# A change to a kernel

A Trainium2 kernel in Tile for eight cores. Each change is traced through the code before it is run; then its result is given, and at the end why.

## The inputs

From the reference program:

~~~python
D_MODEL = 1024
BATCH = 1
SEQ = 512
DEPTH = 1
D_PLE = 256
EPS = 1e-6
GLA_HEADS = 4
GLA_DK = 64
GLA_DV = 128
GLA_LOWRANK = 16
GLA_TAU = 16.0
GLA_CHUNK = 64
GLA_QK = GLA_HEADS * GLA_DK
GLA_V = GLA_HEADS * GLA_DV
CONV_WIDTH = D_MODEL // 2
CONV_K = 3
D_MIX = GLA_V + CONV_WIDTH
IN_SPLIT_SIZES = (GLA_QK, GLA_QK, GLA_V, GLA_V, GLA_LOWRANK, CONV_WIDTH, CONV_WIDTH, CONV_WIDTH)
D_IN = sum(IN_SPLIT_SIZES)
IN_SPLIT_POINTS = tuple(int(c) for c in np.cumsum(IN_SPLIT_SIZES)[:-1])
N_GROUPS = 4
EXPERTS_PER_GROUP = 4
N_EXPERTS = N_GROUPS * EXPERTS_PER_GROUP
TOP_K = 2
D_EXPERT = D_MODEL // 2
kernel_name = "hymba_gla_shortconv_hiermoe_ple"
_drawn_inputs = setup_float32
def setup_float32(seed: int = 0) -> dict:
    key = jax.random.key(0)
    ks = jax.random.split(key, 24)
    f32 = jnp.float32
    def nrm(k, shape, scale):
        return jax.random.normal(k, shape, f32) * scale
    def gain(k, shape):
        return 1.0 + 0.02 * jax.random.normal(k, shape, f32)
    L = DEPTH
    return {
        "x": nrm(ks[0], (BATCH, SEQ, D_MODEL), 1.0),
        "p": nrm(ks[1], (DEPTH, BATCH, SEQ, D_PLE), 1.0),
        "g_mix": gain(ks[2], (L, D_MODEL)),
        "w_in": nrm(ks[3], (L, D_MODEL, D_IN), D_MODEL ** -0.5),
        "w_gla_gate": nrm(ks[4], (L, GLA_LOWRANK, GLA_QK), GLA_LOWRANK ** -0.5),
        "b_gla_gate": nrm(ks[5], (L, GLA_QK), 0.1),
        "g_gla_out": gain(ks[6], (L, GLA_DV)),
        "w_conv": nrm(ks[7], (L, CONV_K, CONV_WIDTH), CONV_K ** -0.5),
        "w_out": nrm(ks[8], (L, D_MIX, D_MODEL), D_MIX ** -0.5),
        "g_moe": gain(ks[9], (L, D_MODEL)),
        "w_group": nrm(ks[10], (L, D_MODEL, N_GROUPS), D_MODEL ** -0.5),
        "b_group": nrm(ks[11], (L, N_GROUPS), 0.01),
        "w_router": nrm(ks[12], (L, D_MODEL, N_EXPERTS), D_MODEL ** -0.5),
        "b_router": nrm(ks[13], (L, N_EXPERTS), 0.01),
        "w_exp_gate": nrm(ks[14], (L, N_EXPERTS, D_MODEL, D_EXPERT), D_MODEL ** -0.5),
        "w_exp_up": nrm(ks[15], (L, N_EXPERTS, D_MODEL, D_EXPERT), D_MODEL ** -0.5),
        "w_exp_down": nrm(ks[16], (L, N_EXPERTS, D_EXPERT, D_MODEL), D_EXPERT ** -0.5),
        "g_ple": gain(ks[17], (L, D_MODEL)),
        "w_ple_gate": nrm(ks[18], (L, D_MODEL, D_MODEL), D_MODEL ** -0.5),
        "w_ple_proj": nrm(ks[19], (L, D_PLE, D_MODEL), D_PLE ** -0.5),
        "g_final": gain(ks[20], (D_MODEL,)),
    }
def setup_float32(seed=0):
    import zlib
    import numpy as np
    out = dict(_drawn_inputs(seed))
    spreads = {}
    factors = {'b_gla_gate': 2.73,
     'g_gla_out': 5.081,
     'g_moe': 3.58,
     'b_group': 4.377,
     'b_router': 8.0,
     'g_ple': 8.0,
     'g_final': 2.952}
    for name, (base, spread) in spreads.items():
        noise = np.random.default_rng([zlib.crc32(name.encode()), seed]).standard_normal(out[name].shape)
        drawn = base * np.exp(spread * noise) if base else spread * noise
        out[name] = __import__('jax').numpy.asarray(drawn.astype(out[name].dtype))
    for name, factor in factors.items():
        out[name] = (out[name] * factor).astype(out[name].dtype)
    return out
def setup_inputs():
    return {k: jnp.asarray(v).astype(jnp.bfloat16) for k, v in setup_float32(0).items()}
~~~

## The kernel

This version passes the check below. Parts that the changes do not touch are left out, as marked.

~~~python
import math
from concourse import bass, mybir
F32 = mybir.dt.float32
BF16 = mybir.dt.bfloat16
I32 = mybir.dt.int32
ALU = mybir.AluOpType
ACT = mybir.ActivationFunctionType
AX = mybir.AxisListType
GROUPS = [list(range(8))]
EPS = 1e-6
CAP = 128
def input_shard_spec():
    eight = ("core_a", "core_b", "hbm")
    return {
        "w_exp_gate": (None, eight, None, None),
        "w_exp_up": (None, eight, None, None),
        "w_exp_down": (None, eight, None, None),
    }
def kernel(tc, ins, outs):
    nc = tc.nc
    V, S, G, T, SP = nc.vector, nc.scalar, nc.gpsimd, nc.tensor, nc.sync
    out = outs[0][0]
    with tc.sbuf_pool(name="sb", bufs=1) as sb, tc.sbuf_pool(name="wk", bufs=2) as wk, \
            tc.psum_pool(name="pt", bufs=2) as pt, tc.psum_pool(name="pm", bufs=4) as pm, \
            tc.psum_pool(name="ps", bufs=1) as psm, tc.psum_pool(name="pw", bufs=1) as pw:
        shared = {"hall": "t8a", "allf": "t8a", "wcub": "t8b", "ob": "t8b", "hh": "t4a", "xg": "t4a",
                  "hl": "t4b", "yy": "t4b"}
        def tile(shape, dt, name):
            return sb.tile(shape, dt, name=name, tag=shared.get(name, name))
        def mmt(dt=F32, cols=512):
            return pm.tile([128, cols], dt, name="mm", tag="mm")
        def mst(dt=F32, cols=512):
            return psm.tile([128, cols], dt, name="ms", tag="ms")
        def after(ins_, before, why="order"):
            tc.add_manual_dep(ins_.ins, before.ins.name, NOSYNC, reason=why)
        def trt(dt=BF16, cols=1024):
            return pt.tile([128, cols], dt, name="tr", tag="tr")
        NOSYNC = mybir.DependencyInfo(mybir.DependencyClass.NoSync, mybir.DependencyReason.DATA)
# ... lines 39 to 44 left out
        scrap = pw.tile([128, 512], F32, name="scrap")
        def warm(n, after=None):
            for _ in range(n):
                w = T.matmul(scrap[:], lhsT=ones[:], rhs=hot[:], start=True, stop=True)
                if after is not None:
                    tc.add_manual_dep(w.ins, after.ins.name, NOSYNC, reason="in the wait behind this one")
            return w
        with tc.high_priority():
            spid = SP.partition_id()
            vpid = V.partition_id()
        S.preload_act_table_set("natural_log_exp_and_others")
        w0 = warm(4)
        x_dram = ins["x"][0]
        w_in = ins["w_in"][0].rearrange("(k p) f -> p k f", p=128)
        rows = tile([24, 128], BF16, "rows")
        rows2 = tile([5, 128], BF16, "rows2")
        S.dma_start(out=rows[0:8, :], in_=ins["g_mix"][0].rearrange("(k p) -> k p", p=128))
        S.dma_start(out=wa[:, :, 0:16], in_=w_in[:, :, 1536:1552])
        S.dma_start(out=rows[8:16, :], in_=ins["g_moe"][0].rearrange("(k p) -> k p", p=128))
        S.dma_start(out=rows[16:24, :], in_=ins["g_ple"][0].rearrange("(k p) -> k p", p=128))
        head_s = SP.snap(spid // 2, min_val=0, max_val=3)
        half_s = SP.snap(spid % 2, min_val=0, max_val=1)
        xt = tile([128, 2, 1024], BF16, "xt")
# ... lines 68 to 71 left out
        wcub = tile([128, 3, 8, 128], BF16, "wcub")
        wgate = tile([16, 64], BF16, "wgate")
# ... lines 74 to 87 left out
        xown = tile([128, 512], BF16, "xown")
# ... lines 89 to 91 left out
        gated = {}
        def load(event, dst, src):
            gated.setdefault(event, []).append(SP.dma_start(out=dst, in_=src))
        def fire(event, ins_):
            for d in gated.pop(event, ()):
                tc.add_manual_dep(d.ins, ins_.ins.name,
                                  mybir.DependencyInfo(mybir.DependencyClass.Sync, mybir.DependencyReason.DATA),
                                  reason="keep the DMA queues free for the exchange")
        wout = tile([128, 8, 1024], BF16, "wout")
        wo_src = ins["w_out"][0].rearrange("(k p) f -> p k f", p=128)
        gfin = tile([128, 512], BF16, "gfin")
# ... lines 103 to 106 left out
        wpg = tile([128, 8, 1024], BF16, "wpg")
# ... lines 108 to 138 left out
        idb = tile([128, 128], BF16, "idb")
        G.affine_select(out=idb[:], in_=ones[:], pattern=[[-1, 128]], compare_op=ALU.is_equal,
                        fill=0.0, base=0, channel_multiplier=1)
        idf = tile([128, 128], F32, "idf")
# ... lines 143 to 147 left out
        spread = tile([16, 4, 32], BF16, "spread")
        G.tensor_copy(spread[:], idb[0:16, 0:32].unsqueeze(1).broadcast_to([16, 4, 32]))
        causal = tile([128, 128], BF16, "causal")
        G.affine_select(out=causal[:], in_=ones[:], pattern=[[1, 128]], compare_op=ALU.is_ge,
                        fill=0.0, base=0, channel_multiplier=-1)
# ... lines 153 to 160 left out
        strict = tile([128, 128], BF16, "strict")
        G.affine_select(out=strict[:], in_=ones[:], pattern=[[1, 128]], compare_op=ALU.is_gt,
                        fill=0.0, base=0, channel_multiplier=-1)
        iota = tile([128, 128], F32, "iota")
        G.iota(iota[:], pattern=[[1, 128]], base=0, channel_multiplier=0,
               allow_small_or_imprecise_dtypes=True)
        eps_o = tile([128, 1], F32, "eps_o")
        G.memset(eps_o[:], 128 * EPS)
        eps_d = tile([128, 1], F32, "eps_d")
        G.memset(eps_d[:], 1024 * EPS)
        def rsqrt(dst, src, eps):
            V.tensor_scalar(dst, src, eps, None, ALU.add)
            G.tensor_tensor(dst, dst, mhalf[:, 0:dst.shape[1]], ALU.pow)
        def rsqrt_act(dst, src, eps):
            S.activation(dst, src, ACT.Ln, bias=eps[:])
            return S.activation(dst, dst, ACT.Exp, scale=-0.5)
        cps = mst(BF16, 1024)
        one = T.transpose(cps[:, 0:24], rows[:], idb[0:24, 0:24])
        after(one, w0)
        w0 = warm(5, one)
        cols = tile([128, 29], F32, "cols")
        V.tensor_copy(cols[:, 0:24], cps[:, 0:24])
        gmix, gmoe, gple = cols[:, 0:8], cols[:, 8:16], cols[:, 16:24]
        wcv, bz = cols[:, 24:27], cols[:, 27:28]
        gout = tile([128, 1], F32, "gout")
        rt = tile([128, 2], F32, "rt")
        sq0 = wk.tile([128, 1024], BF16, name="sq")
        S.activation(sq0[:], xt[:, 0], ACT.Square, accum_out=rt[:, 0:1])
        sq1 = wk.tile([128, 1024], BF16, name="sq")
        V.scalar_tensor_tensor(sq1[:], xt[:, 1], 1.0, xt[:, 1], ALU.mult, ALU.mult, accum_out=rt[:, 1:2])
        hh = tile([128, 8, 258], BF16, "hh")
        hl = tile([128, 8, 258], BF16, "hl")
        tpv = []
        for q in range(2):
            tpv.append(trt()[:].rearrange("p (k t) -> p k t", k=4))
            for k in range(4):
                for m in range(2):
                    one = T.transpose(tpv[q][:, k, m * 128:(m + 1) * 128],
                                xt[:, m, (q * 4 + k) * 128:(q * 4 + k + 1) * 128], idb[:])
                    if k == 0:
                        after(one, w0)
        order = [q * 4 + k for k in range(4) for q in range(2)]
        for kk in order:
            S.activation(hh[:, kk, 2:258], tpv[kk // 4][:, kk % 4], ACT.Copy, scale=gmix[:, kk:kk + 1])
            last_lo = V.scalar_tensor_tensor(hl[:, kk, 2:258], tpv[kk // 4][:, kk % 4], gmix[:, kk:kk + 1], hh[:, kk, 2:258],
                                   ALU.mult, ALU.subtract)
        hx = (hh, hl)
        tph = mst(BF16, 1024)
        T.transpose(tph[:, 0:16], xh[:], idb[0:16, 0:16])
        xhf = tile([128, 2, 8], F32, "xhf")
        one = V.tensor_copy(xhf[:], tph[:, 0:16].rearrange("p (t k) -> p t k", t=2))
        xhq = tile([128, 2, 8], F32, "xhq")
        G.tensor_tensor(xhq[:], xhf[:], xhf[:], ALU.mult)
        G.tensor_tensor(xhf[:], xhf[:], gmix.unsqueeze(1).broadcast_to([128, 2, 8]), ALU.mult)
        G.tensor_copy(hh[:, :, 0:2].rearrange("p k t -> p t k"), xhf[:])
        G.tensor_tensor(hl[:, :, 0:2].rearrange("p k t -> p t k"), xhf[:],
                        hh[:, :, 0:2].rearrange("p k t -> p t k"), ALU.subtract)
        after(V.tensor_scalar(rt[:], rt[:], 1024 * EPS, None, ALU.add), last_lo)
        G.tensor_tensor(rt[:], rt[:], mhalf[:], ALU.pow)
        V.tensor_scalar(rt[:], rt[:], 32.0, None, ALU.mult)
        dg = tile([128, 2, 128], F32, "dg")
        prb = mst()
        for m in range(2):
            V.tensor_scalar(dg[:, m], idf[:], rt[:, m:m + 1], None, ALU.mult)
            T.matmul(prb[:, m * 128:(m + 1) * 128], lhsT=onesq[:], rhs=dg[:, m], start=True, stop=True)
        rB = tile([128, 258], F32, "rB")
        S.copy(rB[:, 2:258], prb[:, 0:256])
        pa, pkq = mmt(), mmt()
        pc = [mmt(), mmt()]
        def step(t, i, kk, parts):
            first, last = t == 0 and i == 0, t == 1 and i == 7
            if "a" in parts:
                g = kk // 2
                T.matmul(pa[g * 32:(g + 1) * 32, 0:256], lhsT=wa[:, kk], rhs=hx[t][:, kk, 2:258],
                         start=(t == 0 and kk % 2 == 0), stop=(t == 1 and kk % 2 == 1), tile_position=(0, g * 32))
            if "k" in parts:
                T.matmul(pkq[:, 0:256], lhsT=wkq[:, kk], rhs=hx[t][:, kk, 2:258], start=first, stop=last)
            for n, part in enumerate("cu"):
                if part in parts:
                    T.matmul(pc[n][:, 0:258], lhsT=wcub[:, n, kk], rhs=hx[t][:, kk, 0:258], start=first, stop=last)
# ... lines 241 to 246 left out
        for i, kk in enumerate(order):
            step(0, i, kk, "u")
        for t in range(2):
            for i, kk in enumerate(order):
                step(t, i, kk, "a")
        for i, kk in enumerate(order):
            step(1, i, kk, "k")
        aT = tile([128, 256], F32, "aT")
        V.tensor_tensor(aT[:], pa[:, 0:256], rB[:, 2:258], ALU.mult)
        tpr = mst(BF16, 1024)
        T.transpose(tpr[:, 0:5], rows2[:], idb[0:5, 0:5])
        V.tensor_copy(cols[:, 24:29], tpr[:, 0:5])
        V.tensor_scalar(gout[:], cols[:, 28:29], math.sqrt(128.0), None, ALU.mult)
        prh = mst()
        T.matmul(prh[:, 0:16], lhsT=onesq[:], rhs=xhq[:].rearrange("p t k -> p (t k)"), start=True, stop=True)
        rh2 = tile([128, 2], F32, "rh2")
        V.tensor_reduce(out=rh2[:], in_=prh[:, 0:16].rearrange("p (t k) -> p t k", t=2), axis=AX.X, op=ALU.add)
        rsqrt(rh2[:], rh2[:], 1024 * EPS)
        V.tensor_scalar(rB[:, 0:2], rh2[:], 32.0, hm[:], ALU.mult, ALU.mult)
        pwg = mst()
        T.matmul(pwg[:, 0:128], lhsT=spread[:].rearrange("a c k -> a (c k)"),
                 rhs=wgate[:].unsqueeze(1).broadcast_to([16, 2, 64]), start=True, stop=True)
        wgf = tile([128, 128], F32, "wgf")
        V.tensor_copy(wgf[:], pwg[:, 0:128])
        for i, kk in enumerate(order):
            step(1, i, kk, "cu")
        pz = trt(F32, 512)
        T.matmul(pz[:, 0:256], lhsT=wgf[:], rhs=aT[:], start=True, stop=True)
        kq = tile([128, 4, 64], F32, "kq")
        V.tensor_tensor(kq[:].rearrange("p n t -> p (n t)"), pkq[:, 0:256], rB[:, 2:258], ALU.mult)
        pb = mmt()
        n = 0
        for t in range(2):
            for k in range(8):
                T.matmul(pb[:, 0:256], lhsT=wcub[:, 2, k], rhs=hx[t][:, k, 2:258], start=(n == 0), stop=(n == 15))
                n += 1
        pc.append(pb)
# ... lines 284 to 323 left out
        ryc = tile([128, 8, 2, 32], BF16, "ryc")
        ryg = tile([128, 8, 2, 32], BF16, "ryg")
        with tc.collective(replica_groups=GROUPS, shared_outs=[every[:], ryc[:], ryg[:]], sems=3) as cc:
# ... lines 327 to 341 left out
            inc = cc.remote_dma_broadcast_einops(
                ryc[:], yc[:].rearrange("p c (s i) -> p c s i", i=32), remote_sem=cc.sems[1],
                rearrange="R p c S i -> S p R c i")
            cc.wait_inc(cc.sems[1], inc, acquire=[ryc[:]])
            vg = tile([128, 2, 256], F32, "vg")
            v, gg = vg[:, :, 0:128], vg[:, :, 128:256]
# ... lines 348 to 388 left out
            cc.wait_inc(cc.sems[0], inc, acquire=[every[:]])
            po = [mmt() for m in range(2)]
            for m in range(2):
                one = T.matmul(po[m][:, 0:128], lhsT=sT[:, m], rhs=v[:, m], start=True, stop=False)
                after(one, pu_last)
            one = T.matmul(po[1][:, 0:128], lhsT=q2[:].rearrange("p n t -> p (n t)"), rhs=u0[:], start=False, stop=False)
            px = mmt()
            def outproj(g, ry, n):
                rya = ry[:].rearrange("p (a b) c i -> p a b c i", b=2)
                for c in range(2):
                    for a in range(4):
                        for h in range(2):
                            for b in range(2):
                                o = h * 64 + b * 32
                                last = T.matmul(px[o:o + 32, :], lhsT=rya[:, a, b, c, :], tile_position=(0, o),
                                                rhs=wout[:, g * 4 + a, h * 512:(h + 1) * 512],
                                                start=(n == 0), stop=(n == 15))
                        n += 1
                return last
            out1 = outproj(1, ryc, 0)
            tpp = mst(BF16, 1024)
            for k in range(2):
                T.transpose(tpp[:, k * 64:(k + 1) * 64], pown[:, k * 128:(k + 1) * 128], idb[0:64, 0:64])
            pT = tile([128, 2, 64], BF16, "pT")
            V.tensor_copy(pT[:], tpp[:, 0:128].rearrange("p (k n) -> p k n", k=2))
            gs = tile([128, 2, 128], F32, "gs")
            S.activation(gs[:], gg, ACT.Abs)
            S.activation(gs[:], gs[:], ACT.Exp, scale=-1.0)
            S.activation(gs[:], gs[:], ACT.Ln, bias=1.0)
            V.scalar_tensor_tensor(gs[:], gg, 0.0, gs[:], ALU.min, ALU.subtract)
# ... lines 419 to 426 left out
            for m in range(2):
                T.matmul(po[m][:, 0:128], lhsT=qs[:, 2 * m:2 * m + 2].rearrange("p n t -> p (n t)"), rhs=rs[:],
                         start=False, stop=True)
                S.activation(sqo[:, m], po[m][:, 0:128], ACT.Square, accum_out=ro[:, m:m + 1])
                V.tensor_tensor(yb[:, m], po[m][:, 0:128], gs[:, m], ALU.mult)
            rsqrt_act(ro[:], ro[:], eps_o)
            ty = trt(F32, 512)
            for m in range(2):
                V.tensor_scalar(yb[:, m], yb[:, m], ro[:, m:m + 1], None, ALU.mult)
                T.transpose(ty[:, m * 128:(m + 1) * 128], yb[:, m], idf[:])
            yg = tile([128, 2, 256], BF16, "yg")
            V.tensor_scalar(yg[:, 0], ty[:, 0:256], gout[:], None, ALU.mult)
            got = V.scalar_tensor_tensor(yg[:, 1], ty[:, 0:256], gout[:], yg[:, 0], ALU.mult, ALU.subtract)
            fire("y", got)
            inc = cc.remote_dma_broadcast_einops(
                ryg[:], yg[:].rearrange("p c (s i) -> p c s i", i=32), remote_sem=cc.sems[2],
                rearrange="R p c S i -> S p R c i")
            cc.wait_inc(cc.sems[2], inc, acquire=[ryg[:]])
        pair = tile([128, 128], F32, "pair")
        one = G.tensor_tensor(pair[:, 0:64], idf[:, 0:64], idf[:, 64:128], ALU.add)
        G.tensor_copy(pair[:, 64:128], pair[:, 0:64])
        fold = tile([128, 4, 64], BF16, "fold")
        G.memset(fold[:], 0.0)
        fold16 = tile([128, 16], F32, "fold16")
        one = V.tensor_reduce(out=fold16[:], in_=idf[:].rearrange("p (r i) -> p i r", i=16), axis=AX.X, op=ALU.add)
        after(one, got)
        for j in range(4):
            G.tensor_copy(fold[:, j, j * 16:(j + 1) * 16], fold16[:])
        outproj(0, ryg, 8)
        x1 = tile([128, 512], F32, "x1")
        V.tensor_tensor(x1[:], px[:], xown[:], ALU.add)
        def row_rstd(src, name, act=False):
            ssn = tile([128, 1], F32, name + "_s")
            sq = wk.tile([128, 1024], BF16, name="sq")
            S.activation(sq[:, 0:512], src, ACT.Square, accum_out=ssn[:])
            pr = trt(F32, 512)
            T.matmul(pr[:, 0:1], lhsT=pair[:], rhs=ssn[:], start=True, stop=True)
            r = tile([128, 1], F32, name + "_r")
            if act:
                rsqrt_act(r[:], pr[:, 0:1], eps_d)
            else:
                rsqrt(r[:], pr[:, 0:1], 1024 * EPS)
            return r
        wrf = tile([128, 8, 20], F32, "wrf")
        V.tensor_tensor(wrf[:], wrt[:], gmoe.unsqueeze(2).broadcast_to([128, 8, 20]), ALU.mult)
        V.tensor_scalar(wrf[:], wrf[:], 32.0, None, ALU.mult)
        px1 = trt(F32, 512)
        for c in range(4):
            T.transpose(px1[:, c * 128:(c + 1) * 128], x1[:, c * 128:(c + 1) * 128], idf[:])
        r1 = row_rstd(x1[:], "n1", act=True)
        hs = tile([128, 512], BF16, "hs")
        V.tensor_scalar(hs[:], x1[:], r1[:], 32.0, ALU.mult, ALU.mult)
        x1T = tile([128, 4, 128], F32, "x1T")
        S.copy(x1T[:], px1[:].rearrange("p (c n) -> p c n", c=4))
        hall = tile([128, 4, 1024], BF16, "hall")
        def route():
            plg = mmt()
            for h in range(2):
                for c in range(4):
                    last = T.matmul(plg[0:64, 0:20], lhsT=x1T[:, c, h * 64:(h + 1) * 64], rhs=wrf[:, h * 4 + c],
                             start=(h == 0 and c == 0), stop=(h == 1 and c == 3))
            warm(8, last)
            lg = tile([64, 20], F32, "lg")
            V.scalar_tensor_tensor(lg[:], plg[0:64, 0:20], r1[0:64, :], brt[:], ALU.mult, ALU.add)
            gm = tile([64, 1], F32, "gm")
            V.tensor_reduce(out=gm[:], in_=lg[:, 0:4], axis=AX.X, op=ALU.max)
            pen = tile([64, 4], F32, "pen")
            V.tensor_scalar(pen[:], lg[:, 0:4], gm[:], -1e30, ALU.is_lt, ALU.mult)
            ml = tile([64, 16], F32, "ml")
            V.tensor_tensor(ml[:].rearrange("p (g e) -> p g e", e=4), lg[:, 4:20].rearrange("p (g e) -> p g e", e=4),
                            pen[:].unsqueeze(2).broadcast_to([64, 4, 4]), ALU.add)
            top = tile([64, 8], F32, "top")
            V.max(top[:], ml[:])
            gd = tile([64, 20], F32, "gd")
            V.tensor_scalar(gd[:, 0:4], lg[:, 0:4], gm[:], None, ALU.subtract)
            V.tensor_scalar(gd[:, 4:20], ml[:], top[:, 0:1], None, ALU.subtract)
            ge = tile([64, 20], F32, "ge")
            last_exp = S.activation(ge[:], gd[:], ACT.Exp)
            gsum = tile([64, 2], F32, "gsum")
            V.tensor_reduce(out=gsum[:, 0:1], in_=ge[:, 0:4], axis=AX.X, op=ALU.add)
            comb = tile([64, 16], F32, "comb")
            V.scalar_tensor_tensor(comb[:], ml[:], top[:, 1:2], ge[:, 4:20], ALU.is_ge, ALU.mult, accum_out=gsum[:, 1:2])
            den = tile([64, 1], F32, "den")
            V.tensor_tensor(den[:], gsum[:, 0:1], gsum[:, 1:2], ALU.mult)
            V.reciprocal(den[:], den[:])
            fire("comb", V.tensor_scalar(comb[:], comb[:], den[:], None, ALU.mult))
            pre = S.preload_act_table_set("silu_and_others")
            tc.add_manual_dep(pre.ins, last_exp.ins.name,
                              mybir.DependencyInfo(mybir.DependencyClass.NoSync, mybir.DependencyReason.DATA),
                              reason="after the last exponential of the routing")
            return comb
        cmb = tile([128, 4, 2], F32, "cmb")
        with tc.collective(replica_groups=GROUPS, shared_outs=[hall[:], cmb[:]], sems=2) as cc:
# ... lines 520 to 529 left out
            cc.wait_inc(rc, incc, acquire=[cmb[:]])
            cc.wait_inc(rh, inc, acquire=[hall[:]])
        selz = tile([128, 14], BF16, "selz")
        G.memset(selz[:, 0:6], 0.0)
# ... lines 534 to 545 left out
        pos = tile([128, 8], F32, "pos")
        V.tensor_tensor(pos[:], ppos[:, 0:8], off[:], ALU.add)
        cnt = tile([1, 1], I32, "cnt")
        V.tensor_reduce(out=cnt[:], in_=pcnt[0:1, 0:2], axis=AX.X, op=ALU.max)
        ob = tile([128, 4, 1024], BF16, "ob")
        def experts(r):
            po_ = pos
            if r:
                po_ = tile([128, 8], F32, f"pos{r}")
                V.tensor_scalar(po_[:], pos[:], float(-CAP * r), None, ALU.add)
            P = tile([128, 4, 2, 128], BF16, "P")
            Pw = tile([128, 4, 2, 128], BF16, "Pw")
# ... lines 558 to 564 left out
            xg = tile([128, 8, 2, 128], BF16, "xg")
            for k in range(8):
                q = mmt()
                for j in range(4):
                    T.matmul(q[:, 0:256], lhsT=hall[:, j, k * 128:(k + 1) * 128],
                             rhs=P[:, j].rearrange("p e s -> p (e s)"), start=(j == 0), stop=(j == 3))
                d = xg[:, k].rearrange("p e s -> p (e s)")
                if k % 2 == 0:
                    S.activation(d, q[:, 0:256], ACT.Copy, scale=gmoe[:, k:k + 1])
                else:
                    V.tensor_scalar(d, q[:, 0:256], gmoe[:, k:k + 1], None, ALU.mult)
            PT = tile([128, 2, 4, 128], BF16, "PT")
            yy = tile([128, 2, 1024], BF16, "yy")
            hid = tile([128, 2, 4, 128], BF16, "hid")
            for e in range(2):
                for f in range(4):
                    fs = slice(f * 128, (f + 1) * 128)
                    qg = mmt()
                    qu = mmt()
                    for k in range(8):
                        T.matmul(qg[:, 0:128], lhsT=wg[:, e, k, fs], rhs=xg[:, k, e], start=(k == 0), stop=(k == 7))
                    for k in range(8):
                        T.matmul(qu[:, 0:128], lhsT=wu[:, e, k, fs], rhs=xg[:, k, e], start=(k == 0), stop=(k == 7))
                    sg = wk.tile([128, 128], F32, name="sg")
                    S.activation(sg[:], qg[:, 0:128], ACT.Silu)
                    V.tensor_tensor(hid[:, e, f], sg[:], qu[:, 0:128], ALU.mult)
            for e in range(2):
                tq = trt()
                for j in range(4):
                    T.transpose(tq[:, j * 128:(j + 1) * 128], Pw[:, j, e], idb[:])
                V.tensor_copy(PT[:, e], tq[:, 0:512].rearrange("p (j t) -> p j t", j=4))
            for e in range(2):
                for h in range(2):
                    q = mmt()
                    for f in range(4):
                        T.matmul(q[:], lhsT=hid[:, e, f], rhs=wd[:, e, f, h * 512:(h + 1) * 512],
                                 start=(f == 0), stop=(f == 3))
                    if h == 0:
                        S.copy(yy[:, e, 0:512], q[:])
                    else:
                        V.tensor_copy(yy[:, e, 512:1024], q[:])
            for j in range(4):
                for h in range(2):
                    q = mmt()
                    for e in range(2):
                        T.matmul(q[:], lhsT=PT[:, e, j], rhs=yy[:, e, h * 512:(h + 1) * 512],
                                 start=(e == 0), stop=(e == 1))
                    d = ob[:, j, h * 512:(h + 1) * 512]
                    if r:
                        V.tensor_tensor(d, q[:], d, ALU.add)
                    elif h == 0:
                        S.copy(d, q[:])
                    else:
                        V.tensor_copy(d, q[:])
        experts(0)
        for kk in range(8):
            V.tensor_scalar(wpg[:, kk], wpg[:, kk], gple[:, kk:kk + 1], None, ALU.mult)
        gf32 = tile([128, 512], F32, "gf32")
        G.tensor_scalar(gf32[:], gfin[:], 32.0, None, ALU.mult)
        nmax = nc.values_load(cnt[0:1, 0:1], min_val=0, max_val=512)
        with tc.If(nmax > CAP):
            for r in range(1, 4):
                experts(r)
        rj = [tile([128, 1024], BF16, f"rj{j}") for j in range(4)]
        with tc.collective(replica_groups=GROUPS, shared_outs=[t[:] for t in rj], sems=4) as cc:
            incs = []
            for j in range(4):
                incs.append(cc.remote_dma_broadcast_einops(
                    rj[j][:], ob[:, j], remote_sem=cc.sems[j], rearrange="R (S i) f -> S (R i) f", sizes={"i": 16}))
            for j in range(4):
                cc.wait_inc(cc.sems[j], incs[j], acquire=[rj[j][:]])
        ppp = mmt()
        for k in range(2):
            for h in range(2):
                T.matmul(ppp[h * 64:(h + 1) * 64, :], lhsT=pT[:, k], rhs=wpp[:, k, h * 512:(h + 1) * 512],
                         start=(k == 0), stop=(k == 1))
        pph = tile([128, 512], F32, "pph")
        S.activation(pph[:], ppp[:], ACT.Copy, scale=0.5)
        C2 = [slice(0, 256), slice(256, 512)]
        px2 = [mmt(), mmt()]
        for c in range(2):
            for h in range(2):
                T.matmul(px2[c][h * 64:(h + 1) * 64, 0:256], lhsT=idf[:, h * 64:(h + 1) * 64], rhs=x1[:, C2[c]],
                         start=True, stop=False)
        for j in range(4):
            for c in range(2):
# ... lines 651 to 666 left out
        for c in range(2):
            sq = wk.tile([128, 1024], BF16, name="sq")
# ... lines 669 to 676 left out
        x3 = tile([128, 512], F32, "x3")
        ss3 = tile([128, 2], F32, "ss3")
        x3g = tile([128, 512], F32, "x3g")
        for c in range(2):
            pgt = mmt()
            for kk in range(8):
                for h in range(2):
                    T.matmul(pgt[h * 64:(h + 1) * 64, 0:256], lhsT=x2T[:, kk % 4, (kk // 4) * 64:(kk // 4) * 64 + 64],
                             rhs=wpg[:, kk, h * 512 + c * 256:h * 512 + (c + 1) * 256], start=(kk == 0), stop=(kk == 7))
            last_tanh = S.activation(th[:, C2[c]], pgt[:, 0:256], ACT.Tanh, scale=r2s[:])
            V.scalar_tensor_tensor(th[:, C2[c]], th[:, C2[c]], 1.0, pph[:, C2[c]], ALU.add, ALU.mult)
            V.tensor_tensor(x3[:, C2[c]], th[:, C2[c]], px2[c][:, 0:256], ALU.add)
            sq = wk.tile([128, 1024], BF16, name="sq")
            V.scalar_tensor_tensor(sq[:, 0:256], x3[:, C2[c]], 1.0, x3[:, C2[c]], ALU.mult, ALU.mult,
                                   accum_out=ss3[:, c:c + 1])
            (G if c == 0 else V).tensor_tensor(x3g[:, C2[c]], x3[:, C2[c]], gf32[:, C2[c]], ALU.mult)
        pre = S.preload_act_table_set("natural_log_exp_and_others")
        tc.add_manual_dep(pre.ins, last_tanh.ins.name, NOSYNC, reason="after the last tanh")
        pr3 = trt(F32, 512)
        for c in range(2):
            T.matmul(pr3[:, 0:1], lhsT=pair[:], rhs=ss3[:, c:c + 1], start=(c == 0), stop=(c == 1))
        r3 = tile([128, 1], F32, "r3")
        rsqrt_act(r3[:], pr3[:, 0:1], eps_d)
        fin = tile([128, 512], BF16, "fin")
        S.activation(fin[:, C2[0]], x3g[:, C2[0]], ACT.Copy, scale=r3[:])
        V.tensor_scalar(fin[:, C2[1]], x3g[:, C2[1]], r3[:], None, ALU.mult)
        allf = tile([128, 8, 512], BF16, "allf")
        with tc.collective(replica_groups=GROUPS, shared_outs=[allf[:]], sems=1) as cc:
            (recv,) = cc.sems
            inc = cc.remote_dma_broadcast_einops(allf[:], fin[:], remote_sem=recv, repeat="R p f -> S p R f")
            cc.wait_inc(recv, inc, acquire=[allf[:]])
        for h in range(2):
            for b in range(2):
# ... lines 710 to 713 left out
~~~

## The check

Each version is built for the chip and then run in the instruction-level simulator with its race detector on. The run must end, and the outputs must be finite and agree with the reference within bounds. A version can fail by a data race, a semaphore race, a deadlock, NaN or inf, wrong values, a read of memory that it has not written, or a refusal by the build. The simulator fills memory that was never written with NaN and refuses most reads of bytes that still belong to an earlier tile. Tile gives a tile its slot at its first write; tiles of one tag take their slots in the order in which the code first writes them, while other ready work may be reordered; a deadlock over slots is found when the kernel is built. The race detector takes semaphore waits and drains, with what follows from them, as order. Queue order serves between TensorE's matmuls and transposes, except in the row-tile case below; on another engine it does not order a compute instruction's write after an earlier compute instruction's read, whatever the distance. It also counts as data races, when nothing orders them, two engines on one PSUM bank and 32-partition quadrant, reads included; two matmuls from different row tiles of one tiling mode into one bank and quadrant; and two Pool instructions in which different Q7 cores both read or both write the same 16 partitions, the cores being counted from each operand's start partition. A wait on an engine's compute instruction covers its earlier compute instructions. Most reads of SBUF or PSUM bytes last written under another tensor's name are refused, padding included.

## Change 1, to the kernel above

~~~diff
--- before.py
+++ after.py
@@ -23,7 +23,7 @@
     with tc.sbuf_pool(name="sb", bufs=1) as sb, tc.sbuf_pool(name="wk", bufs=2) as wk, \
             tc.psum_pool(name="pt", bufs=2) as pt, tc.psum_pool(name="pm", bufs=4) as pm, \
             tc.psum_pool(name="ps", bufs=1) as psm, tc.psum_pool(name="pw", bufs=1) as pw:
-        shared = {"hall": "t8a", "allf": "t8a", "wcub": "t8b", "ob": "t8b", "hh": "t4a", "xg": "t4a",
+        shared = {"hall": "t8a", "allf": "t8a", "wcub": "t8b", "ob": "t8b", "ovf": "wout", "hh": "t4a", "xg": "t4a",
                   "hl": "t4b", "yy": "t4b"}
         def tile(shape, dt, name):
             return sb.tile(shape, dt, name=name, tag=shared.get(name, name))
@@ -53,7 +53,7 @@
             spid = SP.partition_id()
             vpid = V.partition_id()
         S.preload_act_table_set("natural_log_exp_and_others")
-        w0 = warm(4)
+        w0 = warm(6)
         x_dram = ins["x"][0]
         w_in = ins["w_in"][0].rearrange("(k p) f -> p k f", p=128)
         rows = tile([24, 128], BF16, "rows")
@@ -161,23 +161,23 @@
         strict = tile([128, 128], BF16, "strict")
         G.affine_select(out=strict[:], in_=ones[:], pattern=[[1, 128]], compare_op=ALU.is_gt,
                         fill=0.0, base=0, channel_multiplier=-1)
-        iota = tile([128, 128], F32, "iota")
+        iota = tile([128, 128], BF16, "iota")
         G.iota(iota[:], pattern=[[1, 128]], base=0, channel_multiplier=0,
                allow_small_or_imprecise_dtypes=True)
         eps_o = tile([128, 1], F32, "eps_o")
         G.memset(eps_o[:], 128 * EPS)
         eps_d = tile([128, 1], F32, "eps_d")
-        G.memset(eps_d[:], 1024 * EPS)
+        G.memset(eps_d[:], EPS)
         def rsqrt(dst, src, eps):
             V.tensor_scalar(dst, src, eps, None, ALU.add)
             G.tensor_tensor(dst, dst, mhalf[:, 0:dst.shape[1]], ALU.pow)
-        def rsqrt_act(dst, src, eps):
-            S.activation(dst, src, ACT.Ln, bias=eps[:])
+        def rsqrt_act(dst, src, eps, scale=1.0):
+            S.activation(dst, src, ACT.Ln, bias=eps[:], scale=scale)
             return S.activation(dst, dst, ACT.Exp, scale=-0.5)
         cps = mst(BF16, 1024)
         one = T.transpose(cps[:, 0:24], rows[:], idb[0:24, 0:24])
         after(one, w0)
-        w0 = warm(5, one)
+        w0 = warm(2, one)
         cols = tile([128, 29], F32, "cols")
         V.tensor_copy(cols[:, 0:24], cps[:, 0:24])
         gmix, gmoe, gple = cols[:, 0:8], cols[:, 8:16], cols[:, 16:24]
@@ -190,20 +190,20 @@
         V.scalar_tensor_tensor(sq1[:], xt[:, 1], 1.0, xt[:, 1], ALU.mult, ALU.mult, accum_out=rt[:, 1:2])
         hh = tile([128, 8, 258], BF16, "hh")
         hl = tile([128, 8, 258], BF16, "hl")
-        tpv = []
-        for q in range(2):
-            tpv.append(trt()[:].rearrange("p (k t) -> p k t", k=4))
-            for k in range(4):
-                for m in range(2):
-                    one = T.transpose(tpv[q][:, k, m * 128:(m + 1) * 128],
-                                xt[:, m, (q * 4 + k) * 128:(q * 4 + k + 1) * 128], idb[:])
-                    if k == 0:
-                        after(one, w0)
+        tpv = [trt()[:].rearrange("p (k t) -> p k t", k=4) for q in range(2)]
         order = [q * 4 + k for k in range(4) for q in range(2)]
+        for m in range(2):
+            for kk in order:
+                one = T.transpose(tpv[kk // 4][:, kk % 4, m * 128:(m + 1) * 128],
+                                  xt[:, m, kk * 128:(kk + 1) * 128], idb[:])
+                if m == 0 and kk < 2:
+                    after(one, w0)
         for kk in order:
             S.activation(hh[:, kk, 2:258], tpv[kk // 4][:, kk % 4], ACT.Copy, scale=gmix[:, kk:kk + 1])
-            last_lo = V.scalar_tensor_tensor(hl[:, kk, 2:258], tpv[kk // 4][:, kk % 4], gmix[:, kk:kk + 1], hh[:, kk, 2:258],
+            lo = V.scalar_tensor_tensor(hl[:, kk, 2:258], tpv[kk // 4][:, kk % 4], gmix[:, kk:kk + 1], hh[:, kk, 2:258],
                                    ALU.mult, ALU.subtract)
+            if kk == order[2]:
+                mid_lo = lo
         hx = (hh, hl)
         tph = mst(BF16, 1024)
         T.transpose(tph[:, 0:16], xh[:], idb[0:16, 0:16])
@@ -215,7 +215,7 @@
         G.tensor_copy(hh[:, :, 0:2].rearrange("p k t -> p t k"), xhf[:])
         G.tensor_tensor(hl[:, :, 0:2].rearrange("p k t -> p t k"), xhf[:],
                         hh[:, :, 0:2].rearrange("p k t -> p t k"), ALU.subtract)
-        after(V.tensor_scalar(rt[:], rt[:], 1024 * EPS, None, ALU.add), last_lo)
+        after(V.tensor_scalar(rt[:], rt[:], 1024 * EPS, None, ALU.add), mid_lo)
         G.tensor_tensor(rt[:], rt[:], mhalf[:], ALU.pow)
         V.tensor_scalar(rt[:], rt[:], 32.0, None, ALU.mult)
         dg = tile([128, 2, 128], F32, "dg")
@@ -225,6 +225,15 @@
             T.matmul(prb[:, m * 128:(m + 1) * 128], lhsT=onesq[:], rhs=dg[:, m], start=True, stop=True)
         rB = tile([128, 258], F32, "rB")
         S.copy(rB[:, 2:258], prb[:, 0:256])
+        pwg = mst()
+        T.matmul(pwg[:, 0:128], lhsT=spread[:].rearrange("a c k -> a (c k)"),
+                 rhs=wgate[:].unsqueeze(1).broadcast_to([16, 2, 64]), start=True, stop=True)
+        wgf = tile([128, 128], F32, "wgf")
+        V.tensor_copy(wgf[:], pwg[:, 0:128])
+        tpr = mst(BF16, 1024)
+        T.transpose(tpr[:, 0:5], rows2[:], idb[0:5, 0:5])
+        V.tensor_copy(cols[:, 24:29], tpr[:, 0:5])
+        V.tensor_scalar(gout[:], cols[:, 28:29], math.sqrt(128.0), None, ALU.mult)
         pa, pkq = mmt(), mmt()
         pc = [mmt(), mmt()]
         def step(t, i, kk, parts):
@@ -253,25 +262,16 @@
             step(1, i, kk, "k")
         aT = tile([128, 256], F32, "aT")
         V.tensor_tensor(aT[:], pa[:, 0:256], rB[:, 2:258], ALU.mult)
-        tpr = mst(BF16, 1024)
-        T.transpose(tpr[:, 0:5], rows2[:], idb[0:5, 0:5])
-        V.tensor_copy(cols[:, 24:29], tpr[:, 0:5])
-        V.tensor_scalar(gout[:], cols[:, 28:29], math.sqrt(128.0), None, ALU.mult)
+        pz = trt(F32, 512)
+        T.matmul(pz[:, 0:256], lhsT=wgf[:], rhs=aT[:], start=True, stop=True)
+        for i, kk in enumerate(order):
+            step(1, i, kk, "cu")
         prh = mst()
         T.matmul(prh[:, 0:16], lhsT=onesq[:], rhs=xhq[:].rearrange("p t k -> p (t k)"), start=True, stop=True)
         rh2 = tile([128, 2], F32, "rh2")
         V.tensor_reduce(out=rh2[:], in_=prh[:, 0:16].rearrange("p (t k) -> p t k", t=2), axis=AX.X, op=ALU.add)
         rsqrt(rh2[:], rh2[:], 1024 * EPS)
         V.tensor_scalar(rB[:, 0:2], rh2[:], 32.0, hm[:], ALU.mult, ALU.mult)
-        pwg = mst()
-        T.matmul(pwg[:, 0:128], lhsT=spread[:].rearrange("a c k -> a (c k)"),
-                 rhs=wgate[:].unsqueeze(1).broadcast_to([16, 2, 64]), start=True, stop=True)
-        wgf = tile([128, 128], F32, "wgf")
-        V.tensor_copy(wgf[:], pwg[:, 0:128])
-        for i, kk in enumerate(order):
-            step(1, i, kk, "cu")
-        pz = trt(F32, 512)
-        T.matmul(pz[:, 0:256], lhsT=wgf[:], rhs=aT[:], start=True, stop=True)
         kq = tile([128, 4, 64], F32, "kq")
         V.tensor_tensor(kq[:].rearrange("p n t -> p (n t)"), pkq[:, 0:256], rB[:, 2:258], ALU.mult)
         pb = mmt()
@@ -392,20 +392,20 @@
                 one = T.matmul(po[m][:, 0:128], lhsT=sT[:, m], rhs=v[:, m], start=True, stop=False)
                 after(one, pu_last)
             one = T.matmul(po[1][:, 0:128], lhsT=q2[:].rearrange("p n t -> p (n t)"), rhs=u0[:], start=False, stop=False)
-            px = mmt()
-            def outproj(g, ry, n):
+            px = [trt(F32, 512) for c in range(2)]
+            C2 = [slice(0, 256), slice(256, 512)]
+            def outproj(ry, steps):
                 rya = ry[:].rearrange("p (a b) c i -> p a b c i", b=2)
-                for c in range(2):
-                    for a in range(4):
-                        for h in range(2):
-                            for b in range(2):
-                                o = h * 64 + b * 32
-                                last = T.matmul(px[o:o + 32, :], lhsT=rya[:, a, b, c, :], tile_position=(0, o),
-                                                rhs=wout[:, g * 4 + a, h * 512:(h + 1) * 512],
-                                                start=(n == 0), stop=(n == 15))
-                        n += 1
-                return last
-            out1 = outproj(1, ryc, 0)
+                for n in steps:
+                    g, l, a = (1, 0)[n // 8], n // 4 % 2, n % 4
+                    for h in range(2):
+                        for b in range(2):
+                            o = h * 64 + b * 32
+                            for c in range(2):
+                                T.matmul(px[c][o:o + 32, 0:256], lhsT=rya[:, a, b, l, :], tile_position=(0, o),
+                                         rhs=wout[:, g * 4 + a, h * 512 + c * 256:h * 512 + (c + 1) * 256],
+                                         start=(n == 0), stop=(n == 15))
+            outproj(ryc, range(0, 5))
             tpp = mst(BF16, 1024)
             for k in range(2):
                 T.transpose(tpp[:, k * 64:(k + 1) * 64], pown[:, k * 128:(k + 1) * 128], idb[0:64, 0:64])
@@ -429,6 +429,7 @@
                          start=False, stop=True)
                 S.activation(sqo[:, m], po[m][:, 0:128], ACT.Square, accum_out=ro[:, m:m + 1])
                 V.tensor_tensor(yb[:, m], po[m][:, 0:128], gs[:, m], ALU.mult)
+            outproj(ryc, range(5, 8))
             rsqrt_act(ro[:], ro[:], eps_o)
             ty = trt(F32, 512)
             for m in range(2):
@@ -452,32 +453,28 @@
         after(one, got)
         for j in range(4):
             G.tensor_copy(fold[:, j, j * 16:(j + 1) * 16], fold16[:])
-        outproj(0, ryg, 8)
+        outproj(ryg, range(8, 16))
         x1 = tile([128, 512], F32, "x1")
-        V.tensor_tensor(x1[:], px[:], xown[:], ALU.add)
-        def row_rstd(src, name, act=False):
-            ssn = tile([128, 1], F32, name + "_s")
-            sq = wk.tile([128, 1024], BF16, name="sq")
-            S.activation(sq[:, 0:512], src, ACT.Square, accum_out=ssn[:])
-            pr = trt(F32, 512)
-            T.matmul(pr[:, 0:1], lhsT=pair[:], rhs=ssn[:], start=True, stop=True)
-            r = tile([128, 1], F32, name + "_r")
-            if act:
-                rsqrt_act(r[:], pr[:, 0:1], eps_d)
-            else:
-                rsqrt(r[:], pr[:, 0:1], 1024 * EPS)
-            return r
         wrf = tile([128, 8, 20], F32, "wrf")
         V.tensor_tensor(wrf[:], wrt[:], gmoe.unsqueeze(2).broadcast_to([128, 8, 20]), ALU.mult)
-        V.tensor_scalar(wrf[:], wrf[:], 32.0, None, ALU.mult)
-        px1 = trt(F32, 512)
-        for c in range(4):
-            T.transpose(px1[:, c * 128:(c + 1) * 128], x1[:, c * 128:(c + 1) * 128], idf[:])
-        r1 = row_rstd(x1[:], "n1", act=True)
+        x1T = tile([128, 4, 128], F32, "x1T")
+        ss1 = tile([128, 2], F32, "ss1")
+        for c in range(2):
+            V.tensor_tensor(x1[:, C2[c]], px[c][:, 0:256], xown[:, C2[c]], ALU.add)
+            sq = wk.tile([128, 1024], BF16, name="sq")
+            S.activation(sq[:, 0:256], x1[:, C2[c]], ACT.Square, accum_out=ss1[:, c:c + 1])
+            px1 = mmt()
+            for i in range(2):
+                T.transpose(px1[:, i * 128:(i + 1) * 128], x1[:, c * 256 + i * 128:c * 256 + (i + 1) * 128], idf[:])
+            V.tensor_copy(x1T[:, 2 * c:2 * c + 2], px1[:, 0:256].rearrange("p (c n) -> p c n", c=2))
+        pr1 = mst()
+        for c in range(2):
+            T.matmul(pr1[:, 0:1], lhsT=pair[:], rhs=ss1[:, c:c + 1], start=(c == 0), stop=(c == 1))
+        r1 = tile([128, 1], F32, "r1")
+        rsqrt_act(r1[:], pr1[:, 0:1], eps_d, 1.0 / 1024)
         hs = tile([128, 512], BF16, "hs")
-        V.tensor_scalar(hs[:], x1[:], r1[:], 32.0, ALU.mult, ALU.mult)
-        x1T = tile([128, 4, 128], F32, "x1T")
-        S.copy(x1T[:], px1[:].rearrange("p (c n) -> p c n", c=4))
+        S.activation(hs[:, C2[0]], x1[:, C2[0]], ACT.Copy, scale=r1[:])
+        V.tensor_scalar(hs[:, C2[1]], x1[:, C2[1]], r1[:], None, ALU.mult)
         hall = tile([128, 4, 1024], BF16, "hall")
         def route():
             plg = mmt()
@@ -548,7 +545,7 @@
         cnt = tile([1, 1], I32, "cnt")
         V.tensor_reduce(out=cnt[:], in_=pcnt[0:1, 0:2], axis=AX.X, op=ALU.max)
         ob = tile([128, 4, 1024], BF16, "ob")
-        def experts(r):
+        def experts(r, PT, yy):
             po_ = pos
             if r:
                 po_ = tile([128, 8], F32, f"pos{r}")
@@ -573,8 +570,6 @@
                     S.activation(d, q[:, 0:256], ACT.Copy, scale=gmoe[:, k:k + 1])
                 else:
                     V.tensor_scalar(d, q[:, 0:256], gmoe[:, k:k + 1], None, ALU.mult)
-            PT = tile([128, 2, 4, 128], BF16, "PT")
-            yy = tile([128, 2, 1024], BF16, "yy")
             hid = tile([128, 2, 4, 128], BF16, "hid")
             for e in range(2):
                 for f in range(4):
@@ -592,7 +587,7 @@
                 tq = trt()
                 for j in range(4):
                     T.transpose(tq[:, j * 128:(j + 1) * 128], Pw[:, j, e], idb[:])
-                V.tensor_copy(PT[:, e], tq[:, 0:512].rearrange("p (j t) -> p j t", j=4))
+                V.tensor_copy(PT[e], tq[:, 0:512])
             for e in range(2):
                 for h in range(2):
                     q = mmt()
@@ -600,39 +595,53 @@
                         T.matmul(q[:], lhsT=hid[:, e, f], rhs=wd[:, e, f, h * 512:(h + 1) * 512],
                                  start=(f == 0), stop=(f == 3))
                     if h == 0:
-                        S.copy(yy[:, e, 0:512], q[:])
+                        S.copy(yy[e][:, 0:512], q[:])
                     else:
-                        V.tensor_copy(yy[:, e, 512:1024], q[:])
-            for j in range(4):
-                for h in range(2):
-                    q = mmt()
-                    for e in range(2):
-                        T.matmul(q[:], lhsT=PT[:, e, j], rhs=yy[:, e, h * 512:(h + 1) * 512],
-                                 start=(e == 0), stop=(e == 1))
-                    d = ob[:, j, h * 512:(h + 1) * 512]
-                    if r:
-                        V.tensor_tensor(d, q[:], d, ALU.add)
-                    elif h == 0:
-                        S.copy(d, q[:])
-                    else:
-                        V.tensor_copy(d, q[:])
-        experts(0)
-        for kk in range(8):
-            V.tensor_scalar(wpg[:, kk], wpg[:, kk], gple[:, kk:kk + 1], None, ALU.mult)
-        gf32 = tile([128, 512], F32, "gf32")
-        G.tensor_scalar(gf32[:], gfin[:], 32.0, None, ALU.mult)
+                        last = V.tensor_copy(yy[e][:, 512:1024], q[:])
+            return last
+        def scatter(j, PT, yy, on_pool):
+            for h in range(2):
+                q = mmt()
+                for e in range(2):
+                    T.matmul(q[:], lhsT=PT[e][:, j * 128:(j + 1) * 128], rhs=yy[e][:, h * 512:(h + 1) * 512],
+                             start=(e == 0), stop=(e == 1))
+                d = ob[:, j, h * 512:(h + 1) * 512]
+                if h == 0 and on_pool:
+                    part = wk.tile([128, 512], BF16, name="part")
+                    S.copy(part[:], q[:])
+                    G.tensor_tensor(d, part[:], d, ALU.add)
+                else:
+                    last = V.tensor_tensor(d, q[:], d, ALU.add)
+            return last
+        def fold_gain(kk, behind, on_act=False):
+            if on_act:
+                one = S.activation(wpg[:, kk], wpg[:, kk], ACT.Copy, scale=gple[:, kk:kk + 1])
+            else:
+                one = V.tensor_scalar(wpg[:, kk], wpg[:, kk], gple[:, kk:kk + 1], None, ALU.mult)
+                after(one, behind)
+        yy0 = tile([128, 2, 1024], BF16, "yy")
+        PT0 = tile([128, 2, 512], BF16, "PT")
+        G.memset(ob[:], 0.0)
+        last = experts(0, [PT0[:, e] for e in range(2)], [yy0[:, e] for e in range(2)])
         nmax = nc.values_load(cnt[0:1, 0:1], min_val=0, max_val=512)
         with tc.If(nmax > CAP):
+            ovf = tile([128, 8, 1024], BF16, "ovf")
             for r in range(1, 4):
-                experts(r)
+                PTr, yyr = [ovf[:, 2 + e, 0:512] for e in range(2)], [ovf[:, e] for e in range(2)]
+                experts(r, PTr, yyr)
+                for j in range(4):
+                    scatter(j, PTr, yyr, False)
         rj = [tile([128, 1024], BF16, f"rj{j}") for j in range(4)]
         with tc.collective(replica_groups=GROUPS, shared_outs=[t[:] for t in rj], sems=4) as cc:
             incs = []
             for j in range(4):
+                last = scatter(j, [PT0[:, e] for e in range(2)], [yy0[:, e] for e in range(2)], j < 3)
                 incs.append(cc.remote_dma_broadcast_einops(
                     rj[j][:], ob[:, j], remote_sem=cc.sems[j], rearrange="R (S i) f -> S (R i) f", sizes={"i": 16}))
             for j in range(4):
                 cc.wait_inc(cc.sems[j], incs[j], acquire=[rj[j][:]])
+        for kk in range(8):
+            fold_gain(kk, last, kk > 5)
         ppp = mmt()
         for k in range(2):
             for h in range(2):
@@ -640,7 +649,6 @@
                          start=(k == 0), stop=(k == 1))
         pph = tile([128, 512], F32, "pph")
         S.activation(pph[:], ppp[:], ACT.Copy, scale=0.5)
-        C2 = [slice(0, 256), slice(256, 512)]
         px2 = [mmt(), mmt()]
         for c in range(2):
             for h in range(2):
@@ -689,14 +697,14 @@
             sq = wk.tile([128, 1024], BF16, name="sq")
             V.scalar_tensor_tensor(sq[:, 0:256], x3[:, C2[c]], 1.0, x3[:, C2[c]], ALU.mult, ALU.mult,
                                    accum_out=ss3[:, c:c + 1])
-            (G if c == 0 else V).tensor_tensor(x3g[:, C2[c]], x3[:, C2[c]], gf32[:, C2[c]], ALU.mult)
+            (G if c == 0 else V).tensor_tensor(x3g[:, C2[c]], x3[:, C2[c]], gfin[:, C2[c]], ALU.mult)
         pre = S.preload_act_table_set("natural_log_exp_and_others")
         tc.add_manual_dep(pre.ins, last_tanh.ins.name, NOSYNC, reason="after the last tanh")
         pr3 = trt(F32, 512)
         for c in range(2):
             T.matmul(pr3[:, 0:1], lhsT=pair[:], rhs=ss3[:, c:c + 1], start=(c == 0), stop=(c == 1))
         r3 = tile([128, 1], F32, "r3")
-        rsqrt_act(r3[:], pr3[:, 0:1], eps_d)
+        rsqrt_act(r3[:], pr3[:, 0:1], eps_d, 1.0 / 1024)
         fin = tile([128, 512], BF16, "fin")
         S.activation(fin[:, C2[0]], x3g[:, C2[0]], ACT.Copy, scale=r3[:])
         V.tensor_scalar(fin[:, C2[1]], x3g[:, C2[1]], r3[:], None, ALU.mult)
~~~

### Trace

1. Hunks in order.
- `shared` gains `"ovf": "wout"`, a pool tag. `warm(4)` becomes 6 and `warm(5, one)` becomes 2; both write `scrap`.
- `iota` becomes BF16. `eps_d` holds EPS, and `rsqrt_act` gains `scale`.
- The `xt` transposes are reordered, m outermost, into `tpv` (tag "tr"). The `rt` add goes behind `mid_lo`.
- `pwg` and `tpr` (tag "ms") move up. `pz` (tag "tr") and the "cu" steps move ahead of `prh`.
- `px` turns from one `mmt()` into `[trt(F32, 512) for c in range(2)]`. `outproj` takes step ranges 0–4, 5–7 and 8–15.
- `x1`, its transposes and its norm are split over two halves: `px1` is `mmt`, `pr1` is `mst`, `ss1` is new. `row_rstd` is removed.
- `experts` takes `PT, yy`; `scatter` and `fold_gain` are new, `ob` is zeroed by Pool, `ovf` and `part` are new.
- `gf32` is removed. `gfin` feeds `x3g`, and `r3` uses scale 1/1024.

2. Start-up. `iota` counts 0 to 127, and bf16 holds integers up to 256 exactly. Is `last_lo` still needed? Its only printed use became `mid_lo`, set at `kk == order[2]`, which the loop always reaches. `order` is 0, 4, 1, 5, 2, 6, 3, 7; each kk writes columns `m*128` of its own (q, k) cell, so over m = 0, 1 all 16 blocks are written once. `m == 0 and kk < 2` orders kk 0 and 1 behind `w0`; this is only a scheduling hint. The warm counts change nothing that is read.

3. The "ms" tag, one slot. Printed order up to `prh` is now `cps`, `tph`, `prb`, `pwg`, `tpr`, `prh`. `pwg` is read by the copy to `wgf`, `tpr` by the copy to `cols[:, 24:29]`, `prb` by `S.copy(rB...)`. Each reader depends on nothing allocated later, so each release can come. Lines 241 to 246 and 284 to 323 are left out.

4. `pz` on "tr": tpv[0] and tpv[1] hold the two slots until the eight `hl` operations read them. `pz` needs `wgf` and `aT`; `aT` needs `pa`, which needs hh and hl. Those are made by the very readers of tpv, so the slot frees first. No cycle here.

5. Norm arithmetic. Before: Ln(ss + 1024·EPS), Exp(-0.5·), then ×32. Now Ln(ss/1024 + EPS), giving 32 times the old value. The 32 vanished from `wrf`, `hs` and (through `gf32`) `x3g`, so the three uses of `r1` and `r3` agree. `eps_o` keeps 128·EPS with scale 1.0. Lines 669 to 676, which make `r2s`, are left out; whether they use `eps_d`, `row_rstd` or the old factor cannot be judged.

6. `outproj` indices. n = 0: g 1, l 0, a 0. n = 4: g 1, l 1, a 0. n = 7: g 1, l 1, a 3. n = 8: g 0, l 0, a 0. n = 15: g 0, l 1, a 3. That gives 16 steps, with `start` at 0 and `stop` at 15. Each output is 32 partitions at `o`, each px[c] its own bank, 256 columns; within one bank and quadrant one group runs. The values are right if the instructions can run.

7. Slots of "tr" for `px`. The pool is `tc.psum_pool(name="pt", bufs=2)`, unchanged, and `trt` always uses tag "tr". The four pools take 2 + 4 + 1 + 1 = 8 banks, so "tr" has exactly two slots of one bank. `outproj(ryc, range(0, 5))` makes the first writes, at n = 0: px[0] takes one slot and px[1] the other (once `pz` and any user in the unseen lines have been released). Both slots are now full. When are they freed? The last accesses to px are the reads `V.tensor_tensor(x1[:, C2[c]], px[c][:, 0:256], xown[:, C2[c]], ALU.add)`, which follow `outproj(ryg, range(8, 16))`.

8. Is any other "tr" tile written between? Yes: `ty = trt(F32, 512)`, kept as context after `outproj(ryc, range(5, 8))`, and first written by `T.transpose(ty[:, m * 128:(m + 1) * 128], yb[:, m], idf[:])`. This is a third live tile on two slots. In the old code px was an `mmt`, so `ty` always had a "tr" slot to take.

9. Could one px be released before `ty`? Follow the needs. `ty` needs px[0] or px[1] released. Release needs the add into x1, which reads the group after n = 15. Steps 8 to 15 have `lhsT=rya` from `ryg`. `ryg` arrives by `remote_dma_broadcast_einops(ryg[:], yg[:]...)` and `cc.wait_inc(cc.sems[2], inc, acquire=[ryg[:]])`. `yg` is written by `V.tensor_scalar(yg[:, 0], ty[:, 0:256], gout[:], ...)`, which reads `ty`. The chain closes: ty → px release → ryg → yg → ty.

10. Could reordering rescue it by giving `ty` a slot before px? Tiles of one tag are first written in code order, and px[0] and px[1] come first at n = 0. Could px be narrower than a bank so that both share one? Each is its own tile of [128, 512] F32, 2 KiB, one full bank, and PSUM tiles are padded to a bank. The cycle holds on every schedule, and no runtime value enters it.

11. Remaining places. `px1` as `mmt`: po's readers are done before x1, so slots free. `ovf` takes the tag of `wout`, same 16 KiB per partition; the last reads of wout are in outproj, earlier. `ob` is zeroed by Pool after `wcub` is read; all scatters add to it, and `scatter(j, ...)` covers both halves. In `scatter`, Pool reads only SBUF (`part`, `d`), PSUM being read by ScalarE or VectorE. `PT0` and `yy0` are written in `experts(0)` before the scatters; `ovf[:, 2 + e, 0:512]` and `ovf[:, e]` are disjoint. Part of `experts` is left out. Space: `gf32` (2 KiB) and `iota` growth are given back, against `part` at 2 × 1 KiB; the total does not matter much.

12. Weighing. The arithmetic and new buffers look sound where printed. The certain fault is the slot cycle of steps 7 to 10: three tiles of tag "tr" live at once on two slots, with the first two freed only through the third. It should be met when the slots are assigned, before any simulation. The forecast is a deadlock found by the build.

Verdict before the run: it deadlocks (chance of passing: 3 in 100).

### Result

The version deadlocked.

~~~text
concourse.bass_interp.DeadlockException: Deadlock detected!
Tile tr_612 (needed by I-614, InstMatmult from kernel.py::437) is waiting for a slot of tag 'tr' (without tag= or offset=, a tile's tag is its name) of pool 'pt' (bufs=2); all of that tag's slots are held by tr_521, tr_522.
If the tiles on a line above must be live at the same time, raise bufs= for their tag or give some of them another tag.
Core 0, ins I-183, InstDMACopy from kernel.py::94 deadlocked waiting for instruction I-619, InstTensorScalarPtr from kernel.py::440 to complete in instruction I-183
Core 0, ins I-184, InstDMACopy from kernel.py::94 deadlocked waiting for instruction I-619, InstTensorScalarPtr from kernel.py::440 to complete in instruction I-184
Core 0, ins I-187, InstDMACopy from kernel.py::94 deadlocked waiting for instruction I-770, InstTensorScalarPtr from kernel.py::509 to complete in instruction I-187
Core 0, ins I-188, InstDMACopy from kernel.py::94 deadlocked waiting for instruction I-770, InstTensorScalarPtr from kernel.py::509 to complete in instruction I-188
Core 0, ins I-192, InstDMACopy from kernel.py::94 deadlocked wait
~~~

## Trying a fix

Steps 7 to 10 found it: tr_612 is `ty`, needed by the transpose at line 437; tr_521 and tr_522 are the two `px` tiles. I-619 (line 440) is a waiting reader of `ty`. The message is cut. `ty` needs another tag; "mm" just lost its long-lived `px`.

~~~diff
--- before.py
+++ after.py
@@ -432,5 +432,5 @@
             outproj(ryc, range(5, 8))
             rsqrt_act(ro[:], ro[:], eps_o)
-            ty = trt(F32, 512)
+            ty = mmt()
             for m in range(2):
                 V.tensor_scalar(yb[:, m], yb[:, m], ro[:, m:m + 1], None, ALU.mult)
~~~

`ty` needs one of four "mm" slots; both `po` tiles are read before `yb` is finished, and `yg` then frees `ty`, so no return path through `px` remains. Its shape stays one bank, and the pools still take eight. The next printed "tr" tile comes after `px` is read. Left-out uses of `eps_d` and `iota`, and the overflow path in `ovf`, are the likely remaining risks, though all look modest. Chance of passing: 86 in 100.

The patched version passed the check.

The run confirms that moving `ty` to "mm" breaks the cycle and that the rest of the change passes the check; no version was run on a chip. Which "mm" tiles lines 348 to 388 and 419 to 426 use is not printed, so that a slot comes free for `ty` rests on the run. The patch cures the fault for the check: it adds no order by hand and keeps the split `px` on "tr". `ty` now shares the four "mm" slots. The forecast's worries about left-out uses of `eps_d` and `iota` were guesses; no failure came of them. `mst()` for `ty` might also serve, but was not run.

## Why change 1 failed

A slot is freed only after its tile's last access. This is Tile's rule, since a tile's release depends on all its accesses; the message itself shows only that `ty` waits while both slots are held. So a tile that its own tag's holders wait for can never get their slot. In the kernel before, `px` was one `mmt()`, so `ty` did not have to wait for it.

On a chip. The build stops while the instructions are being ordered, so no program exists and nothing reaches a chip.

The trace in hindsight. The forecast was right. Steps 7 to 9 decided it, and they hold; step 10 rightly rules out reordering. Recounted: 2 + 4 + 1 + 1 is 8 banks, 16 outproj steps, `order` as listed. One phrase is false: step 11 speaks of "`iota` growth", but going from F32 to BF16 the tile shrinks from 512 to 256 bytes per partition. The forecast does not rest on it.

Step 5 left `r2s` open because its lines are left out, and step 11 left part of `experts` open. The patched version carries those lines unchanged and passes, so the check found no fault in them. Step 11's "the total does not matter much" formed no space sum; the patched version shows that it fits. The runs showed no second fault.

To carry over. When an accumulator moves to another PSUM tag, count, against that tag's slots, the tiles of that tag first written between its first write and its last read, and check whether its last read depends on one of them.
